# A change to a kernel

A Trainium2 kernel in raw Bass. Each change is traced through the code before it is run; then its result is given, and at the end why.

## The inputs

From the reference program:

~~~python
D_MODEL = 1024
BATCH = 1
SEQ = 256
DEPTH = 2
N_MIXERS = 2
N_CONV_LAYERS = (DEPTH + 1) // 2
N_ATTN_LAYERS = DEPTH // 2
D_FF = 2816
CONV_WIDTH = 3
HEAD_DIM = 64
N_HEADS = D_MODEL // HEAD_DIM
DILATION_GROUPS = ((128, 1), (512, 4), (2048, 16))
N_GROUPS = len(DILATION_GROUPS)
BLOCK = 128
N_BUCKETS = 32
MAX_EXACT = N_BUCKETS // 2
MAX_DISTANCE = 2048
RMS_EPS = 1e-6
NEG_INF = -1e30
DEPTH_2 = 1
RET_HEADS = 4
RET_DK = 128
RET_DV = D_MODEL // RET_HEADS
GDN_HEADS = 4
GDN_DK = 128
GDN_DV = D_MODEL // GDN_HEADS
CHUNK = 64
CONV_K = 4
N_GROUPS_2 = 4
EXPERTS_PER_GROUP = 4
TOP_K = 2
D_FF_EXPERT = 512
ROPE_BASE = 10000.0
NORM_EPS = 1e-6
L2_EPS = 1e-6
N_MOD = 6
RET_QK = RET_HEADS * RET_DK
RET_V = RET_HEADS * RET_DV
GDN_QK = GDN_HEADS * GDN_DK
GDN_V = GDN_HEADS * GDN_DV
IN_WIDTHS = (RET_QK, RET_QK, RET_V, RET_V, GDN_QK, GDN_QK, GDN_V, GDN_V, GDN_HEADS, GDN_HEADS, D_MODEL, D_MODEL)
D_IN = sum(IN_WIDTHS)
F32 = jnp.float32
_drawn_inputs = setup_inputs
def setup_inputs(seed=0):
    out = dict(first_inputs(seed))
    for name, value in second_inputs(seed + 1).items():
        if name != "x":
            out[name + "_2"] = value
    return out
def setup_inputs(seed=0):
    import zlib
    import numpy as np
    out = dict(_drawn_inputs(seed))
    spreads = {}
    factors = {'attn_q_gain': 7.848,
     'attn_k_gain': 7.566,
     'mod_b_2': 4.138,
     'norm_mix_w_2': 8.0,
     'gdn_a_log_2': 4.455,
     'gdn_dt_bias_2': 3.543,
     'gdn_norm_w_2': 8.0,
     'norm_ffn_w_2': 8.0,
     'b_group_2': 8.0,
     'b_router_2': 33.427}
    for name, (base, spread) in spreads.items():
        noise = np.random.default_rng([zlib.crc32(name.encode()), seed]).standard_normal(out[name].shape)
        drawn = base * np.exp(spread * noise) if base else spread * noise
        out[name] = jnp.asarray(drawn.astype(out[name].dtype))
    for name, factor in factors.items():
        out[name] = (out[name] * factor).astype(out[name].dtype)
    return out
~~~

## The kernel

This version passes the check below. Parts that the changes do not touch are left out, as marked.

~~~python
from contextlib import ExitStack
import numpy as np
import concourse.bass as bass
from concourse import mybir
F32 = mybir.dt.float32
F32R = mybir.dt.float32r
ALU = mybir.AluOpType
ACT = mybir.ActivationFunctionType
AX_X = mybir.AxisListType.X
P = 128
T = 256
TT = T // P
D = 1024
KT = D // P
D_FF = 2816
STEP_F = 256
N_FFN = D_FF // STEP_F
EXPERTS, D_EXP = 16, 512
N_MOE = EXPERTS * D_EXP // STEP_F
GROUPS, EPG = 4, 4
HEADS, DH = 16, 64
# ... lines 22 to 24 left out
RH, DK, DV = 4, 128, 256
# ... lines 26 to 31 left out
U_FFN = 3 * N_FFN
U_CONV, U_ATT, U_MIX, U_OUT = 12, 36, 32, 4
U0 = {}
_at = 0
for _name, _n in (("ffn0", U_FFN), ("conv", U_CONV), ("conv_out", U_OUT), ("ffn1", U_FFN), ("ffn2", U_FFN),
                  ("att", U_ATT), ("att_out", U_OUT), ("ffn3", U_FFN), ("mix", U_MIX), ("mix_out", U_OUT),
                  ("moe", 3 * N_MOE)):
    U0[_name] = _at
    _at += _n
COL = {}
_at = 0
for _name, _n in (("ffn1", 16), ("mix", 16), ("ffn2", 16), ("conv", 24), ("nmix2", 8), ("nffn2", 8), ("c", 8),
                  ("qgain", 3), ("kgain", 3)):
    COL[_name] = _at
    _at += _n
ROWS_A = _at
for _name, _n in (("modb", 48), ("taps", 64)):
    COL[_name] = _at
    _at += _n
ROWS_B = _at - ROWS_A
N_COLS = _at
RQ, RK, RV, RG, GQKV, GZ, GA, GATE_A, GATE_B = 0, 512, 1024, 2048, 3072, 5120, 6144, 6152, 7176
D_IN = 8200
CHUNKS = (("rq", RQ), ("rk", RK), ("rv0", RV), ("rv1", RV + 512),
# ... lines 56 to 62 stand in the diff
    with ExitStack() as ctx:
        sems = {}
        ORDER = {
            "mix_scalar": (("gd_abs", 1), ("gd_exp", 2), ("gd_beta", 1), ("ret_qkT", 4), ("ret_ss", 8), ("ret_rms", 1), ("gd_tok0", 4),
                           ("gd_sq", 2), ("gd_rms", 1), ("gd_egc", 2), ("gd_decay", 2), ("gd_qkT", 4), ("gd_at_copy", 2),
                           ("gd_qkT2", 2), ("gd_qg_copy", 1), ("gd_y_copy", 2 * (LEVELS - 1)), ("gd_u_copy0", 2), ("gd_w_copy", 1),
# ... lines 69 to 78 left out
        for counter, steps in ORDER.items():
            done = 0
            for name, n in steps:
                AT[name], COUNTER[name] = done, counter
                done += n
        def S(name):
            name = COUNTER.get(name, name)
            if name not in sems:
                sems[name] = ctx.enter_context(nc.semaphore(name))
            return sems[name]
# ... lines 89 to 99 left out
        cols = sb("cols", [P, N_COLS])
        ident = sb("ident", [P, P])
        ones = sb("ones", [P, P])
# ... lines 103 to 107 left out
        modcol = sb("modcol", [P, 4, KT])
        cs = sb("cs", [P, KT])
        amix = sb("amix", [P, 2, KT])
        ps = ctx.enter_context(nc.psum_tensor("ps", [P, 8, 512], F32))
        GU = [(0, 1), (2, 3)]
        ACC = [4, 5, 6, 7]
# ... lines 114 to 121 left out
        with ExitStack() as sc:
            rows_a, rows_b = sb("rows_a", [P, P], F32, sc), sb("rows_b", [P, P], F32, sc)
            FM = ffn_memory(sc, "ffn")
# ... lines 125 to 130 left out
            mod_acc = sb("modacc", [P, 4, 512], F32, sc)
        with ExitStack() as sc:
            y_hi = sb("y_hi", [P, KT, T], F32R, sc)
            y_lo = sb("y_lo", [P, KT, T], F32R, sc)
            c_sb = sb("c_sb", [P, 2, T], F32, sc)
# ... lines 136 to 155 left out
        part = [w16[:, i * 1024:i * 1024 + 1024].rearrange("p (t n) -> p t n", t=TT) for i in range(4)]
        stage, sqr, qnorm = part[0:2], part[2], [part[3], qnorm1]
        att_o = xn
        gate_row = sb("gate_row", [P, 2, D])
        with ExitStack() as sc:
            FM3 = ffn_memory(sc, "ffn3")
            mod_raw3 = [sb(f"modraw3{i}", [P, 4, 512], F32, sc) for i in range(2)]
            mod_part3 = sb("modpart3", [P, 512], F32, sc)
            mod_acc3 = sb("modacc3", [P, 4, 512], F32, sc)
            modb_row = sb("modb_row", [1, 2, D], F32, sc)
# ... lines 166 to 209 left out
        with ExitStack() as sc:
            FMM = ffn_memory(sc, "moe")
# ... lines 212 to 222 left out
            sel = sb("sel", [EXPERTS, EXPERTS, P], F32, sc)
            now = sb("now", [P, D], F32, sc)
            moe_g = sb("moe_g", [P, TT, D], F32, sc)
        def load_unit(sp, u, halves, it=None, per=0):
            if u >= RAW:
# ... lines 228 to 240 stand in the diff
        def pe_wait_unit(pe, u, it=None, per=0):
            pe.wait_ge(S("lo_ready"), u + 1 if it is None else it * per + (u + 1))
        def wait_used(eng, u, it=None, per=0):
            eng.wait_ge(S("pair_used"), u + 1 if it is None else it * per + (u + 1))
        def warm(n, bank):
            for _ in range(n):
                nc.tensor.matmul(ps[:, bank, 0:P], ident[:, :], ones[:, :], start=True, stop=True, skip_group_check=True)
        def product(dst, w_hi, w_lo, x_hi, x_lo, start, stop):
            nc.tensor.matmul(dst, w_hi, x_hi, start=start, stop=False, skip_group_check=True)
            nc.tensor.matmul(dst, w_hi, x_lo, start=False, stop=False, skip_group_check=True)
            return nc.tensor.matmul(dst, w_lo, x_hi, start=False, stop=stop, skip_group_check=True)
        def out_unit(pe, u, o_hi, o_lo, k0, first, last, it=None, per=0):
# ... lines 253 to 255 left out
            order = [(k, t) for t in range(TT) for k in range(2)] if last else [(k, t) for k in range(2) for t in range(TT)]
            for k, t in order:
                for n in range(2):
                    ts, ns = slice(t * P, t * P + P), slice(n * 512, n * 512 + 512)
                    last_mm = product(ps[:, ACC[2 * t + n], :], o_hi[:, k0 + k, ts], o_lo[:, k0 + k, ts],
                                      w_hi[:, k, ns], w_lo[:, k, ns], first and k == 0, last and k == 1)
                if last and (k, t) == (1, 0):
                    last_mm.then_inc(S("acc_tile0"), 1)
            last_mm.then_inc(S("pair_used"), 1)
        def tok_unit(pe, u, half, banks, turn=None):
# ... lines 266 to 268 left out
            for k in range(4):
                kk = 4 * half + k
                wait_pair(pe, turn, kk)
                for t in range(TT):
                    ts = slice(t * P, t * P + P)
                    last = product(ps[:, banks[t], :], xT_hi[:, kk, ts], xT_lo[:, kk, ts], w_hi[:, k, :],
                                   w_lo[:, k, :], kk == 0, kk == KT - 1)
            last.then_inc(S("pair_used"), 1)
        def feat_unit(pe, u, bank, turn=None):
            pe_wait_unit(pe, u)
            w_hi = hi[u % SPLIT][:, :].rearrange("p (k n) -> p k n", k=KT)
            w_lo = lo[u % SPLIT][:, :].rearrange("p (k n) -> p k n", k=KT)
            for k in range(KT):
                wait_pair(pe, turn, k)
                for f in range(2):
                    fs = slice(f * P, f * P + P)
                    last = product(ps[:, bank, f * T:f * T + T], w_hi[:, k, fs], w_lo[:, k, fs], xT_hi[:, k, :],
                                   xT_lo[:, k, :], k == 0 and f == 0, k == KT - 1)
            last.then_inc(S("pair_used"), 1)
# ... lines 288 to 290 left out
        def norm_act(act, n):
# ... lines 292 to 294 left out
            for t in range(TT):
                if n:
                    act.wait_ge(S("h_ready"), 2 * n - 1 + t)
# ... lines 298 to 300 left out
                act.wait_ge(S("norm_sq"), 2 * n + t + 1)
                nc.scalar.activation(rms[:, t:t + 1], ssq[:, t:t + 1], ACT.Sqrt, bias=eps[:, 0:1], scale=1.0 / D).then_inc(S("norm_rms"), 1)
        def norm_dve(dve, n):
            for t in range(TT):
                dve.wait_ge(S("norm_rms"), 2 * n + t + 1)
# ... lines 306 to 323 stand in the diff
                    ins = nc.scalar.activation(val[:, k, :], src, ACT.Identity, scale=scale[:, k:k + 1],
                                               bias=0.0 if shift is None else shift[:, k:k + 1])
                ins.then_inc(S("turned_val"), 1)
        def turn_dve(dve, n):
            for k in range(0, KT, 2):
# ... lines 329 to 333 left out
        def wait_pair(pe, n, k):
            if n is not None and k % 2 == 0:
                pe.wait_ge(S("xT_ready"), KT // 2 * n + k // 2 + 1)
        class Ffn:
            def __init__(self, u0, base, n, mem, experts=False, mod=None):
                self.u0, self.base, self.n, self.mem, self.experts, self.mod = u0, base, n, mem, experts, mod
                self.peel = 3 if n % 2 else 2
                self.loops = (n - self.peel) // 2
            def ab(self, j):
                return self.u0 + (3 * j - 1 if j else 0)
            def out(self, j):
                return self.u0 + 3 * j + (4 if j < self.n - 1 else 2)
# ... lines 346 to 352 left out
        def ffn_sp(sp, f, w_in, w_out, mod_src=None, mod_ring=None, mod_n=0):
# ... lines 354 to 378 left out
            def step(i, it):
# ... lines 380 to 383 left out
                if f.mod is not None and it is not None:
                    b = i - f.peel
                    sp.wait_ge(S(f"mod_free{b}"), it + mod_n * 4)
                    vec = MOD_PAIR[f.mod]
                    src = mod_src.rearrange("o (k p) n -> p (o k) n", p=P)[:, 4 * b:4 * b + 4, :]
                    for v in range(2):
                        sp.dma_start(mod_ring[b][:, :, v * 256:v * 256 + 256],
                                     src[:, :, bass.ds(it * 256 + vec[v] * D, 256)]).then_inc(S(f"mod_loaded{b}"), 16)
            ffn_loop(sp, f, step)
            load_out(f.n - 1, None)
        def ffn_act(act, f):
# ... lines 395 to 401 left out
            def hidden(j, it):
# ... lines 403 to 405 left out
                if J >= 2:
                    act.wait_ge(S("prod_ready"), J - 1 if it is None else it * 2 + (J - 1))
                nc.scalar.activation(m["silu"][b][:, :], ps[:, GU[b][0], :], ACT.Silu).then_inc(S("silu_ready"), 1)
                act.wait_ge(S("prod_ready"), J + 1 if it is None else it * 2 + (J + 1))
# ... lines 410 to 416 left out
        def ffn_dve(dve, f, mod_ring=None, mod_part=None, mod_acc=None, mod_n=0):
            m = f.mem
            def modulation(i, it):
                b = i - f.peel
                dve.wait_ge(S(f"mod_loaded{b}"), it * 32 + (mod_n * 128 + 32))
                for k in range(4):
# ... lines 423 to 430 left out
                    else:
                        dst = mod_part[:, :] if kk < KT - 1 else mod_acc[:, bass.ds(it, 1), :].rearrange("p a n -> p (a n)")
                        ins = nc.vector.scalar_tensor_tensor(dst, src, cs[:, kk:kk + 1], mod_part[:, :], ALU.mult, ALU.add)
# ... lines 434 to 442 left out
            def hidden(j, it):
                b = j % 2
                J = f.base + j
                dve.wait_ge(S("silu_ready"), J + 1 if it is None else it * 2 + (J + 1))
                if J >= 2:
                    dve.wait_ge(S("hid_lo"), J - 1 if it is None else it * 2 + (J - 1))
                ins = nc.vector.tensor_tensor(m["prod"][b][:, :], m["silu"][b][:, :], ps[:, GU[b][1], :], ALU.mult)
                if f.experts:
                    ins.then_inc(S("prod_raw"), 1)
                    dve.wait_ge(S("prod_raw"), j + 1 if it is None else it * 2 + (j + 1))
# ... lines 453 to 455 left out
                    ins = nc.vector.tensor_tensor(pv, pv, wv, ALU.mult)
                ins.then_inc(S("prod_ready"), 1)
                dve.wait_ge(S("hid_hi"), J + 1 if it is None else it * 2 + (J + 1))
# ... lines 459 to 466 left out
        def ffn_pe(pe, f, turn=None):
            m = f.mem
            def step(i, it):
                b = i % 2
                if i >= 2:
                    J = f.base + i
                    pe.wait_ge(S("prod_ready"), J - 1 if it is None else it * 2 + (J - 1))
                for half in range(2):
# ... lines 475 to 478 left out
                    for k in range(4):
                        kk = 4 * half + k
                        wait_pair(pe, turn if i == 0 else None, kk)
                        for g in range(2):
                            for ft in range(2):
                                cs_ = slice(g * 256 + ft * P, g * 256 + ft * P + P)
                                last = product(ps[:, GU[b][g], ft * T:ft * T + T], w_hi[:, k, cs_], w_lo[:, k, cs_],
                                               xT_hi[:, kk, :], xT_lo[:, kk, :], kk == 0 and ft == 0, kk == KT - 1)
                    last.then_inc(S("pair_used"), 1)
                if i:
                    output(i - 1, it)
            def output(j, it):
                J = f.base + j
                pe.wait_ge(S("hid_lo"), J + 1 if it is None else it * 2 + (J + 1))
# ... lines 493 to 495 left out
        LAST_OUT = [U0["ffn0"] + U_FFN - 1, U0["conv_out"] + U_OUT - 1, U0["ffn1"] + U_FFN - 1, U0["ffn2"] + U_FFN - 1,
                    U0["att_out"] + U_OUT - 1, U0["ffn3"] + U_FFN - 1, U0["mix_out"] + U_OUT - 1, U0["moe"] + 3 * N_MOE - 1]
        def wait_acc(eng, last_unit, t):
            if t == 0:
                eng.wait_ge(S("acc_tile0"), LAST_OUT.index(last_unit) + 1)
            else:
                wait_used(eng, last_unit)
        def add_to_h(dve, last_unit, factor):
            for t in range(TT):
                wait_acc(dve, last_unit, t)
                for n in range(2):
                    hs = h[:, t, n * 512:n * 512 + 512]
                    ins = nc.vector.scalar_tensor_tensor(hs, ps[:, ACC[2 * t + n], :], factor, hs, ALU.mult, ALU.add)
                ins.then_inc(S("h_ready"), 1)
        F0 = Ffn(U0["ffn0"], 0, N_FFN, FM, mod=0)
        F1 = Ffn(U0["ffn1"], N_FFN, N_FFN, FM, mod=1)
        F2 = Ffn(U0["ffn2"], 2 * N_FFN, N_FFN, FM)
        F3 = Ffn(U0["ffn3"], 3 * N_FFN, N_FFN, FM3, mod=3)
        FE = Ffn(U0["moe"], 4 * N_FFN, N_MOE, FMM, experts=True)
        def mod_cols_pe(pe, n):
            pe.wait_ge(S("mod_free1"), 4 * (n + 1))
# ... lines 517 to 530 stand in the diff
            nc.vector.scalar_tensor_tensor(amix[:, n, :], modcol[:, 2 * n + 1, :], 1.0, cols[:, b:b + KT], ALU.add,
                                           ALU.mult).then_inc(S("mod_scale"), 1)
        def gates_sp(sp):
            sp.wait_ge(S("h_ready"), 10)
            for v in range(2):
                vec = MOD_PAIR[3][v]
                sp.dma_start(modb_row[:, v, :], a["mod_b"][:, vec * D:vec * D + D]).then_inc(S("gate_bias"), 16)
# ... lines 538 to 544 stand in the diff
            dve.wait_ge(S("mod_free1"), 12)
            for c in range(4):
                part = mod_acc3[0:1, c, :].rearrange("p (v n) -> p v n", v=2)
                nc.vector.tensor_tensor(part, part, modb_row[0:1, :, c * 256:c * 256 + 256], ALU.add).then_inc(S("gate_part"), 1)
# ... lines 549 to 555 stand in the diff
            for t in range(TT):
                wait_acc(dve, last_unit, t)
                for c in range(2):
                    nc.vector.tensor_tensor(tmp[:, t, c * 512:c * 512 + 512], ps[:, ACC[2 * t + c], :],
                                            gate_row[:, v, c * 512:c * 512 + 512], ALU.mult).then_inc(S("gated"), 1)
                dve.wait_ge(S("gated"), 4 * n + 2 * t + 2)
                nc.vector.tensor_tensor(h[:, t, :], h[:, t, :], tmp[:, t, :], ALU.add).then_inc(S("h_ready"), 1)
        def out_sp(sp, u0, w):
            src = w.rearrange("(k p) n -> p k n", p=P)
            for m in range(U_OUT):
                load_unit(sp, u0 + m, halves_k(u0 + m, src[:, 2 * m:2 * m + 2, :], 2))
        def out_act(act, u0):
            for m in range(U_OUT):
                round_unit(act, u0 + m)
        def out_dve(dve, u0):
            for m in range(U_OUT):
                split_unit(dve, u0 + m)
        def out_pe(pe, u0, o_hi, o_lo, turn=None):
# ... lines 574 to 580 stand in the diff
                for part in range(3):
                    u = U0["conv"] + 3 * i + part
                    c = part * D + i * 256
                    load_unit(sp, u, halves_k(u, src[:, :, c:c + 256], KT))
            out_sp(sp, U0["conv_out"], a["conv_w_out"].rearrange("o k n -> (o k) n"))
        def conv_pe(pe, n):
            for i in range(4):
# ... lines 588 to 594 stand in the diff
                out_unit(pe, U0["conv_out"] + m, y_hi, y_lo, 2 * m, m == 0, m == U_OUT - 1)
        def conv_act(act):
            def copy(i):
# ... lines 598 to 604 stand in the diff
                    round_unit(act, U0["conv"] + 3 * i + part)
                    if i and part == 1:
                        copy(i - 1)
            for m in range(U_OUT):
                round_unit(act, U0["conv_out"] + m)
                if m == 1:
                    copy(3)
        def conv_dve(dve):
            nc.vector.memset(vpad[:, :, 0:2], 0.0).then_inc(S("conv_pad"), 1)
            dve.wait_ge(S("conv_pad"), 1)
# ... lines 615 to 621 stand in the diff
                    if lag:
                        dve.wait_ge(S("conv_lag"), 6 * i + 2 * lag)
                    for f in range(2):
                        w = cols[:, COL["conv"] + lag * KT + 2 * i + f:COL["conv"] + lag * KT + 2 * i + f + 1]
                        v = vpad[:, f, 2 - lag:2 - lag + T]
                        if lag == 0:
                            ins = nc.vector.tensor_scalar(cacc[:, f, :], v, w, None, ALU.mult)
                        else:
# ... lines 630 to 636 stand in the diff
                dve.wait_ge(S("conv_hi"), i + 1)
                nc.vector.tensor_tensor(y_lo[:, 2 * i:2 * i + 2, :], yval[:, :, :],
                                        y_hi[:, 2 * i:2 * i + 2, :].bitcast(F32), ALU.subtract).then_inc(S("conv_lo"), 1)
            for i in range(4):
                for part in range(3):
                    split_unit(dve, U0["conv"] + 3 * i + part)
                    if i and part == 1:
                        mix(i - 1)
            for m in range(U_OUT):
# ... lines 646 to 651 stand in the diff
            return ch % 6 < 4
        def qk_index(ch):
            return 4 * (ch // 6) + min(ch % 6, 4)
        def att_sp(sp):
            src = a["attn_w_qkv"].rearrange("o (k p) n -> p (o k) n", p=P)
            for ch in range(NCH):
                for half in range(2):
                    u = U0["att"] + 2 * ch + half
                    load_unit(sp, u, halves_k(u, src[:, 4 * half:4 * half + 4, ch * 512:ch * 512 + 512], 4))
            out_sp(sp, U0["att_out"], a["attn_w_out"].rearrange("o k n -> (o k) n"))
        BIAS_PARTS = 12
        def bias_pool(pool):
# ... lines 664 to 666 left out
            pool.wait_ge(S("bias_masked"), 1)
# ... lines 668 to 675 left out
        def bias_dve(dve):
            dve.wait_ge(S("bias_mm"), 1)
            dve.wait_ge(S("bias_in"), 48)
            nc.vector.tensor_tensor(bvec[:, :], ps[0:ATT_G * HEADS, 5, 0:DIST], bmask[:, :], ALU.add).then_inc(S("bias_masked"), 1)
# ... lines 680 to 688 left out
        def att_pe(pe, n):
            def turn(ch):
# ... lines 691 to 694 left out
                for pr in range(4):
                    for t in range(TT):
                        last = nc.tensor.transpose(ps[:, 4 + 2 * (q % 2) + pr // 2, (pr % 2) * T + t * P:(pr % 2) * T + t * P + P],
                                                   qnorm[q % 2][:, t, pr * P:pr * P + P], ident[:, :])
                last.then_inc(S("qk_turned"), 1)
# ... lines 700 to 709 left out
            LOG, PT, O = {0: 2, 1: 0}, {0: 5, 1: 3}, {0: 6, 1: 7}
            def scores(s):
# ... lines 712 to 715 left out
                for g in range(ATT_G):
                    c = g * w
                    last = nc.tensor.matmul(ps[:, LOG[t] + c // 512, c % 512:c % 512 + w], qT[r:r + DH, g, pr, t * P:t * P + P],
                                            kT[r:r + DH, g, pr, 0:w], start=True, stop=True, skip_group_check=True)
                last.then_inc(S("att_score"), 1)
            def turn_probs(s):
# ... lines 722 to 725 left out
                for c in range(ATT_G * (t + 1)):
                    last = nc.tensor.transpose(ps[:, PT[t] + c // 4, (c % 4) * P:(c % 4) * P + P], prob[t][s // 2 % 2][:, c * P:c * P + P], ident[:, :])
                last.then_inc(S("att_turned"), 1)
            def values(s):
# ... lines 730 to 734 left out
                for g in range(ATT_G):
                    for b in range(nb):
                        c = g * nb + b
                        last = nc.tensor.matmul(ps[:, O[t], (hd % 8) * DH:(hd % 8) * DH + DH], probT[t][:, c * P:c * P + P],
                                                vt[:, g, b, hd * DH:hd * DH + DH], start=(c == 0), stop=(c == ATT_G * nb - 1),
                                                skip_group_check=True)
                last.then_inc(S("att_value"), 1)
# ... lines 742 to 797 left out
        def att_dve(dve, n):
            def norm(ch):
# ... lines 800 to 803 left out
                nc.vector.tensor_reduce(hss[:, :], sqr[:, :, :].rearrange("p t (h d) -> p (t h) d", d=DH), AX_X,
                                        ALU.add).then_inc(S("qk_ss"), 1)
# ... lines 806 to 814 left out
            def evac(ch):
# ... lines 816 to 819 left out
                for half in range(2):
                    k0 = 4 * (c % 2) + 2 * half
                    nc.vector.tensor_scalar(dst[:, g, k0:k0 + 2, :].rearrange("p k t -> p (k t)"), ps[:, 4 + 2 * (q % 2) + half, :],
                                            cols[:, gain:gain + 1], None, ALU.mult).then_inc(S("qk_evac"), 1)
# ... lines 824 to 831 left out
            def logits(s):
# ... lines 833 to 839 left out
                nc.vector.tensor_tensor_reduce(prob[t][hd % 2][:, :].rearrange("p (g w) -> p g w", g=ATT_G),
                                               src.rearrange("p (g w) -> p g w", g=ATT_G), bt[hd % 2][:, :, T - w:T],
                                               1.0, -3.0e38, ALU.add, ALU.max, amax[:, s % 4:s % 4 + 1]).then_inc(S("att_logit"), 1)
                dve.wait_ge(S("att_logit"), s + 1)
                nc.vector.tensor_scalar(namax[:, s % 4:s % 4 + 1], amax[:, s % 4:s % 4 + 1], -1.0, None, ALU.mult).then_inc(S("att_nmax"), 1)
            def half_out(hf):
                dve.wait_ge(S("att_value"), 16 * (hf + 1))
                hs = slice(8 * hf, 8 * hf + 8)
                nc.vector.reciprocal(arec[:, :, hs], asum[:, :, hs]).then_inc(S("att_rec"), 1)
                dve.wait_ge(S("att_rec"), hf + 1)
                for t in range(TT):
                    ins = nc.vector.tensor_tensor(att_o[:, t, hf * 512:hf * 512 + 512].rearrange("p (h d) -> p h d", d=DH),
# ... lines 852 to 890 left out
        def mix_pool(pool):
            pool.wait_ge(S("h_ready"), 12)
# ... lines 893 to 912 left out
        def const_wait(eng):
            eng.wait_ge(S("mix_const"), 160)
        CB2 = 4
        def mix_proj_pe(pe, n):
            pe.wait_ge(S("wab_lo"), 1)
            for t in range(TT):
                for k in range(KT):
                    wait_pair(pe, None if t else n, k)
                    ts = slice(t * P, t * P + P)
                    last = product(ps[:, 4, t * 8:t * 8 + 8], xT_hi[:, k, ts], xT_lo[:, k, ts], wab_hi[:, k, :], wab_lo[:, k, :],
                                   t == 0 and k == 0, k == KT - 1)
            last.then_inc(S("gab_mm"), 1)
# ... lines 925 to 935 left out
        def mix_proj_act(act):
            const_wait(act)
            nc.scalar.activation(wab_hi[:, :, :], wab[:, :, :], ACT.Copy).then_inc(S("wab_hi"), 1)
            def copy(m):
                wait_used(act, U0["mix"] + m)
# ... lines 941 to 955 left out
            def post(c):
                kind = CHUNKS[c][0]
                half = int(kind[2]) if len(kind) == 3 else 0
                hs = slice(half * 512, half * 512 + 512)
# ... lines 960 to 979 left out
        def mix_proj_dve(dve):
# ... lines 981 to 983 left out
            def conv(m):
# ... lines 985 to 987 left out
                for tap in range(GDN_TAPS):
                    if tap:
                        dve.wait_ge(S("gc_tap"), 6 * m + 2 * tap)
                    for f in range(2):
# ... lines 992 to 995 left out
                        else:
                            ins = nc.vector.scalar_tensor_tensor(cacc2[:, f, :], x, w, cacc2[:, f, :], ALU.mult, ALU.add)
# ... lines 998 to 1024 left out
        RO = {0: (0, 1), 1: (2, 3)}
        def ret_pe(pe):
            for x in range(2):
                pe.wait_ge(S("rope_done"), 2 * x + 2)
                src = rot[:, x * 1024:x * 1024 + 1024].rearrange("p (t h d) -> p t h d", t=TT, h=RH)
                for hd in range(RH):
                    for t in range(TT):
                        c = (hd % 2) * T + t * P
                        last = nc.tensor.transpose(ps[:, 2 * x + hd // 2, c:c + P], src[:, t, hd, :], ident[:, :])
                last.then_inc(S("ret_turned"), 1)
            pe.wait_ge(S("ret_qkT"), AT["ret_qkT"] + 4)
            for hd in range(RH):
                q, k = qrT[:, 0, hd, :], qrT[:, 1, hd, :]
                nc.tensor.matmul(ps[:, 4 + hd, 0:T], k[:, 0:P], q, start=True, stop=True, skip_group_check=True)
                nc.tensor.matmul(ps[:, 4 + hd, T:T + P], k[:, P:T], q[:, P:T], start=True, stop=True,
                                 skip_group_check=True).then_inc(S("ret_score"), 1)
            for hd in range(RH):
# ... lines 1042 to 1046 left out
                last = nc.tensor.matmul(ps[:, RO[1][hd // 2], c:c + DV], sT[:, hd, T:T + P], rv[:, 1, v], start=False, stop=True, skip_group_check=True)
# ... lines 1048 to 1076 left out
        def ret_dve(dve):
            for x in range(2):
# ... lines 1079 to 1081 left out
                for c in range(2):
                    for i in range(2):
                        if x or c:
                            dve.wait_ge(S("rope_done"), 2 * x + c)
                        for t in range(TT):
                            ins = nc.vector.tensor_tensor(rtmp[:, i, t, :, :], src[:, t, :, i, :],
# ... lines 1088 to 1100 left out
        def gdn_pe(pe):
            def heads(fn):
                for hd in range(RH):
                    last = fn(hd, slice(hd * P, hd * P + P))
# ... lines 1105 to 1119 left out
            for t in range(TT):
                heads(lambda hd, c: nc.tensor.matmul(ps[:, 5 + t, c], ldB[:, t, hd, :], tri[:, :], start=True, stop=True,
                                                     skip_group_check=True)).then_inc(S("gd_gb"), 1)
# ... lines 1123 to 1130 left out
            for t in range(TT):
                ts = slice(t * P, t * P + P)
                heads(lambda hd, c: nc.tensor.matmul(ps[:, t, c], gT[:, 1, hd, ts], gT[:, 1, hd, ts], start=True, stop=True,
                                                     skip_group_check=True)).then_inc(S("gd_kk"), 1)
            for t in range(TT):
                ts = slice(t * P, t * P + P)
                heads(lambda hd, c: nc.tensor.matmul(ps[:, 2 + t, c], gT[:, 0, hd, ts], gT[:, 1, hd, ts], start=True, stop=True,
                                                     skip_group_check=True)).then_inc(S("gd_qk"), 1)
# ... lines 1139 to 1151 left out
            for lv in range(1, LEVELS):
                for t in range(TT):
# ... lines 1154 to 1156 left out
                    heads(lambda hd, c: nc.tensor.matmul(ps[:, t, c], lvl[lv % 2][:, t, hd, :], inv[:, t, hd, :], start=True, stop=True,
                                                         skip_group_check=True)).then_inc(S("gd_y"), 1)
                for t in range(TT):
                    pe.wait_ge(S("gd_y_copy"), AT["gd_y_copy"] + 2 * (lv - 1) + t + 1)
                    heads(lambda hd, c: nc.tensor.matmul(ps[:, 2 + t, c], invT[:, t, hd, :], ybuf[:, t, hd, :], start=True, stop=True,
                                                         skip_group_check=True))
                    heads(lambda hd, c: nc.tensor.matmul(ps[:, 4 + t, c], ybuf[:, t, hd, :], invT[:, t, hd, :], start=True, stop=True,
                                                         skip_group_check=True)).then_inc(S("gd_ty"), 1)
# ... lines 1165 to 1173 left out
            heads(lambda hd, c: nc.tensor.matmul(ps[:, 4, c], gqk[:, 1, 1, hd, :], invT[:, 1, hd, :], start=True, stop=True,
                                                 skip_group_check=True)).then_inc(S("gd_w"), 1)
# ... lines 1176 to 1256 left out
        def gdn_dve(dve):
            dve.wait_ge(S("gab_mm"), 1)
            for t in range(TT):
                nc.vector.tensor_tensor(th(GX)[:, t, :], ps[:, 4, t * 8:t * 8 + 4], row(DTB, 4), ALU.add).then_inc(S("gd_x"), 1)
            steps = [0]
            def then(ins):
                steps[0] += 1
                ins.then_inc(S("gd_small"), 1)
                dve.wait_ge(S("gd_small"), AT["gd_small"] + steps[0])
# ... lines 1266 to 1278 left out
        def gdn_dve2(dve):
# ... lines 1280 to 1286 left out
            for t in range(TT):
                dve.wait_ge(S("gd_sq"), AT["gd_sq"] + t + 1)
                nc.vector.tensor_reduce(sm[:, QSS0 + t, :], (inv, invT)[t][:, :, :, :].rearrange("p t h n -> p (t h) n"), AX_X,
                                        ALU.add).then_inc(S("gd_ss"), 1)
# ... lines 1291 to 1345 left out
            for m in (inv, invT):
                for t in range(TT):
                    nc.vector.scalar_tensor_tensor(m[:, t, :, :], m[:, t, :, :], -1.0, eye, ALU.mult, ALU.add).then_inc(S("gd_inv0"), 1)
# ... lines 1349 to 1369 left out
            for t in range(TT):
                nc.vector.tensor_tensor(gr[:, t, :], gr[:, t, :], gg[:, t, :], ALU.add).then_inc(S("merged"), 1)
# ... lines 1372 to 1377 left out
        def moe_pool(pool):
            pool.wait_ge(S("h_ready"), 14)
# ... lines 1380 to 1398 left out
        def router_pe(pe, n):
            pe.wait_ge(S("rw_lo"), 1)
            for t in range(TT):
                for k in range(KT):
                    wait_pair(pe, None if t else n, k)
                    ts = slice(t * P, t * P + P)
                    last = product(ps[:, 7, t * 20:t * 20 + 20], xT_hi[:, k, ts], xT_lo[:, k, ts], rw_hi[:, k, :], rw_lo[:, k, :],
                                   t == 0 and k == 0, k == KT - 1)
            last.then_inc(S("rt_mm"), 1)
            pe.wait_ge(S("comb_ready"), 2)
            for t in range(TT):
                last = nc.tensor.transpose(ps[0:EXPERTS, 6, t * P:t * P + P], comb[:, t, :], ident[:, :])
            last.then_inc(S("comb_turned"), 1)
            pe.wait_ge(S("combT_ready"), 1)
            for e in range(EXPERTS):
                last = nc.tensor.matmul(ps[:, e // 2, (e % 2) * T:(e % 2) * T + T], sel[:, e, :], combT[:, :], start=True, stop=True,
                                        skip_group_check=True)
            last.then_inc(S("comb_bcast"), 1)
# ... lines 1417 to 1422 left out
        def router_dve2(dve):
            steps = [0]
            def then(ins):
                steps[0] += 1
                ins.then_inc(S("rt_step"), 1)
                dve.wait_ge(S("rt_step"), steps[0])
# ... lines 1429 to 1477 left out
        def _(sp):
            sp.dma_start(h[:, :, :], a["x"].rearrange("o (t p) d -> p (o t) d", p=P)).then_inc(S("x_loaded"), 16)
# ... lines 1480 to 1489 left out
            for dst, src in tables:
                sp.dma_start(dst, src).then_inc(S("tables"), 16)
# ... lines 1492 to 1500 left out
            ffn_sp(sp, F3, v1[1], v2[1], a["mod_w"], mod_raw3, 2)
            mix_sp(sp)
            ffn_sp(sp, FE, [a["w_gate"].rearrange("o g e k f -> (o g e) k f"), a["w_up"].rearrange("o g e k f -> (o g e) k f")],
                   a["w_down"].rearrange("o g e f n -> (o g e f) n"))
            for t in range(TT):
                sp.wait_ge(S("out_ready"), t + 1)
                sp.dma_start(out.rearrange("o (t p) d -> t p (o d)", p=P)[t], moe_g[:, t, :]).then_inc(S("stored"), 16)
            sp.wait_ge(S("stored"), 32)
        @block.gpsimd
        def _(pool):
            nc.gpsimd.memset(eps[:, :], EPS).then_inc(S("eps_set"), 1)
            nc.gpsimd.memset(ones[:, :], 1.0).then_inc(S("ones_set"), 1)
# ... lines 1513 to 1515 left out
            moe_pool(pool)
        @block.scalar
        def _(act):
            norm_act(act, 0)
            act.wait_ge(S("cols_ready"), 2)
# ... lines 1521 to 1551 stand in the diff
            router_act2(act)
            ffn_act(act, FE)
            norm_act(act, 8)
        @block.vector
        def _(dve):
            norm_dve(dve, 0)
            dve.wait_ge(S("tables_turned"), 2)
            nc.vector.tensor_copy(cols[:, 0:ROWS_A], ps[:, 6, 0:ROWS_A]).then_inc(S("cols_copied"), 1)
            nc.vector.tensor_copy(cols[:, ROWS_A:N_COLS], ps[:, 7, 0:ROWS_B]).then_inc(S("cols_copied"), 1)
            dve.wait_ge(S("cols_copied"), 2)
            g = cols[:, COL["qgain"]:COL["qgain"] + ATT_G]
            nc.vector.tensor_scalar(g, g, DH ** -0.5, None, ALU.mult).then_inc(S("cols_ready"), 2)
            bias_dve(dve)
            turn_dve(dve, 0)
# ... lines 1566 to 1584 stand in the diff
            att_dve(dve, 4)
            norm_dve(dve, 5)
# ... lines 1587 to 1592 stand in the diff
            mix_proj_dve(dve)
            gdn_dve(dve)
            ret_dve(dve)
            gdn_dve2(dve)
            turn_dve(dve, 8)
            out_dve(dve, U0["mix_out"])
            add_gated(dve, U0["mix_out"] + 3, 0, gv_flat, 0)
# ... lines 1600 to 1603 left out
            ffn_dve(dve, FE)
            add_gated(dve, FE.out(N_MOE - 1), 1, moe_g, 1)
# ... lines 1606 to 1608 left out
                dve.wait_ge(S("norm_rstd"), 17 + t)
                nc.vector.scalar_tensor_tensor(moe_g[:, t, :], h[:, t, :], rstd[:, t:t + 1], now[:, :], ALU.mult,
                                               ALU.mult).then_inc(S("out_ready"), 1)
        @block.tensor
        def _(pe):
            pe.wait_ge(S("tables"), 16 * N_TABLES)
# ... lines 1615 to 1643 stand in the diff
            turn_pe(pe, 8, gr, "merged", (1, 2))
            warm(BRIDGE_TURN, 7)
            out_pe(pe, U0["mix_out"], xT_hi, xT_lo, 8)
            turn_norm(7, 9)
            router_pe(pe, 9)
            ffn_pe(pe, FE)
# ... lines 1650 to 1705 left out
~~~

## The check

Each version is built for the chip and then run in the instruction-level simulator with its race detector on. The run must end, and the outputs must be finite and agree with the reference within bounds. A version can fail by a data race, a semaphore race, a deadlock, NaN or inf, wrong values, a read of memory that it has not written, or a refusal by the build. The simulator fills memory that was never written with NaN and refuses most reads of bytes that still belong to an earlier tile.

## Change 1, to the kernel above

~~~diff
--- before.py
+++ after.py
@@ -56,7 +56,7 @@
           ("rg0", RG), ("ga0", GATE_A), ("rg1", RG + 512), ("ga1", GATE_A + 512),
           ("gz0", GZ), ("gb0", GATE_B), ("gz1", GZ + 512), ("gb1", GATE_B + 512))
 MOD_PAIR = {0: (0, 1), 1: (3, 4), 3: (2, 5)}
-BRIDGE_NORM, BRIDGE_TURN, BRIDGE_ATT = 16, 10, 12
+BRIDGE_NORM, BRIDGE_TURN, BRIDGE_ATT = 12, 6, 12
 LEVELS = 7
 DIST = 384
 def build(nc, a, out):
@@ -228,13 +228,26 @@
                 sp.wait_ge(S("lo_ready"), u - RAW + 1 if it is None else it * per + (u - RAW + 1))
             for dst, src in halves:
                 sp.dma_start(dst, src).then_inc(S(f"raw_loaded{u % RAW}"), 16)
+        done = set()
+        def round_ahead(act, first):
+            for u in (first, first + 1):
+                round_unit(act, u)
+                done.add(("a", u))
+        def split_ahead(dve, first):
+            for u in (first, first + 1):
+                split_unit(dve, u)
+                done.add(("s", u))
         def round_unit(act, u, it=None, per=0):
+            if it is None and ("a", u) in done:
+                return
             landed = 32 * (u // RAW + 1)
             act.wait_ge(S(f"raw_loaded{u % RAW}"), landed if it is None else it * (32 * per // RAW) + landed)
             if u >= SPLIT:
                 act.wait_ge(S("pair_used"), u - SPLIT + 1 if it is None else it * per + (u - SPLIT + 1))
             nc.scalar.activation(hi[u % SPLIT][:, :], raw[u % RAW][:, :], ACT.Copy).then_inc(S("hi_ready"), 1)
         def split_unit(dve, u, it=None, per=0):
+            if it is None and ("s", u) in done:
+                return
             dve.wait_ge(S("hi_ready"), u + 1 if it is None else it * per + (u + 1))
             nc.vector.tensor_tensor(lo[u % SPLIT][:, :], raw[u % RAW][:, :], hi[u % SPLIT][:, :].bitcast(F32),
                                     ALU.subtract).then_inc(S("lo_ready"), 1)
@@ -306,18 +319,19 @@
                 nc.vector.reciprocal(rstd[:, t:t + 1], rms[:, t:t + 1]).then_inc(S("norm_rstd"), 1)
                 dve.wait_ge(S("norm_rstd"), 2 * n + t + 1)
                 nc.vector.tensor_scalar(xn[:, t, :], h[:, t, :], rstd[:, t:t + 1], None, ALU.mult).then_inc(S("norm_x"), 1)
+        TURN_BANK = {n: 0 if n in (5, 7, 8) else 4 for n in range(10)}
         def turn_pe(pe, n, src, ready, counts):
             for t in range(TT):
                 pe.wait_ge(S(ready), AT.get(ready, 0) + counts[t])
                 for k in range(KT):
-                    ins = nc.tensor.transpose(ps[:, k // 2, (k % 2) * T + t * P:(k % 2) * T + t * P + P],
+                    ins = nc.tensor.transpose(ps[:, TURN_BANK[n] + k // 2, (k % 2) * T + t * P:(k % 2) * T + t * P + P],
                                               src[:, t, k * P:k * P + P], ident[:, :])
                     if t == TT - 1:
                         ins.then_inc(S("turned"), 1)
         def turn_act(act, n, scale, shift):
             for k in range(KT):
                 act.wait_ge(S("turned"), KT * n + 2 * (k // 2) + 2)
-                src = ps[:, k // 2, (k % 2) * T:(k % 2) * T + T]
+                src = ps[:, TURN_BANK[n] + k // 2, (k % 2) * T:(k % 2) * T + T]
                 if scale is None:
                     ins = nc.scalar.activation(val[:, k, :], src, ACT.Copy)
                 else:
@@ -517,14 +531,14 @@
             for v in range(2):
                 for k in range(KT):
                     c = v * 256 + (k % 2) * P
-                    last = nc.tensor.matmul(ps[:, 0, v * KT + k:v * KT + k + 1], mod_acc[:, k // 2, c:c + P], ones[:, 0:1],
+                    last = nc.tensor.matmul(ps[:, 3, v * KT + k:v * KT + k + 1], mod_acc[:, k // 2, c:c + P], ones[:, 0:1],
                                             start=(v == 0 and k == 0), stop=True, skip_group_check=True)
             last.then_inc(S("mod_turned"), 1)
         def mod_cols_dve(dve, n):
             dve.wait_ge(S("mod_turned"), n + 1)
             for v in range(2):
                 b = COL["modb"] + MOD_PAIR[n][v] * KT
-                nc.vector.tensor_tensor(modcol[:, 2 * n + v, :], ps[:, 0, v * KT:v * KT + KT], cols[:, b:b + KT],
+                nc.vector.tensor_tensor(modcol[:, 2 * n + v, :], ps[:, 3, v * KT:v * KT + KT], cols[:, b:b + KT],
                                         ALU.add).then_inc(S("mod_cols"), 1)
             dve.wait_ge(S("mod_cols"), 2 * n + 2)
             b = COL[("nmix2", "nffn2")[n]]
@@ -538,7 +552,7 @@
         def gates_pe(pe):
             pe.wait_ge(S("gate_part"), 4)
             for c in range(4):
-                last = nc.tensor.matmul(ps[:, c, :], ones[:, :], mod_acc3[:, c, :], start=True, stop=True)
+                last = nc.tensor.matmul(ps[:, ACC[c], :], ones[:, :], mod_acc3[:, c, :], start=True, stop=True)
             last.then_inc(S("gate_sum"), 1)
         def gates_dve(dve):
             dve.wait_ge(S("gate_bias"), 32)
@@ -549,7 +563,7 @@
         def gates_act(act):
             act.wait_ge(S("gate_sum"), 1)
             for c in range(4):
-                nc.scalar.activation(gate_row[:, :, c * 256:c * 256 + 256], ps[:, c, :].rearrange("p (v n) -> p v n", v=2),
+                nc.scalar.activation(gate_row[:, :, c * 256:c * 256 + 256], ps[:, ACC[c], :].rearrange("p (v n) -> p v n", v=2),
                                      ACT.Copy).then_inc(S("gate_row"), 1)
         def add_gated(dve, last_unit, v, tmp, n):
             dve.wait_ge(S("gate_row"), 4)
@@ -574,7 +588,7 @@
             for m in range(U_OUT):
                 wait_pair(pe, turn, 2 * m)
                 out_unit(pe, u0 + m, o_hi, o_lo, 2 * m, m == 0, m == U_OUT - 1)
-        CB = [(4, 5, 6), (0, 1, 2)]
+        CB = [(0, 1, 2), (3, 4, 5), (6, 7, 0), (1, 2, 3)]
         def conv_sp(sp):
             src = a["conv_w_in"].rearrange("o (k p) n -> p (o k) n", p=P)
             for i in range(4):
@@ -588,7 +602,7 @@
                 if i >= 2:
                     pe.wait_ge(S("conv_y"), i - 1)
                 for part in range(3):
-                    feat_unit(pe, U0["conv"] + 3 * i + part, CB[i % 2][part], n if i == part == 0 else None)
+                    feat_unit(pe, U0["conv"] + 3 * i + part, CB[i][part], n if i == part == 0 else None)
             pe.wait_ge(S("conv_y"), 3)
             for m in range(U_OUT):
                 pe.wait_ge(S("conv_lo"), m + 1)
@@ -598,7 +612,7 @@
                 wait_used(act, U0["conv"] + 3 * i + 1)
                 if i:
                     act.wait_ge(S("conv_v"), i)
-                nc.scalar.activation(c_sb[:, :, :].rearrange("p f t -> p (f t)"), ps[:, CB[i % 2][1], :],
+                nc.scalar.activation(c_sb[:, :, :].rearrange("p f t -> p (f t)"), ps[:, CB[i][1], :],
                                      ACT.Copy).then_inc(S("conv_c"), 1)
             for i in range(4):
                 for part in range(3):
@@ -615,7 +629,7 @@
             def mix(i):
                 wait_used(dve, U0["conv"] + 3 * i + 2)
                 dve.wait_ge(S("conv_c"), i + 1)
-                bank = ps[:, CB[i % 2][2], :].rearrange("p (f t) -> p f t", f=2)
+                bank = ps[:, CB[i][2], :].rearrange("p (f t) -> p f t", f=2)
                 nc.vector.tensor_tensor(vpad[:, :, 2:T + 2], c_sb[:, :, :], bank, ALU.mult).then_inc(S("conv_v"), 1)
                 dve.wait_ge(S("conv_v"), i + 1)
                 for lag in range(CONV_TAPS):
@@ -630,7 +644,7 @@
                             ins = nc.vector.scalar_tensor_tensor(cacc[:, f, :], v, w, cacc[:, f, :], ALU.mult, ALU.add)
                         ins.then_inc(S("conv_lag"), 1)
                 dve.wait_ge(S("conv_lag"), 6 * i + 6)
-                bank = ps[:, CB[i % 2][0], :].rearrange("p (f t) -> p f t", f=2)
+                bank = ps[:, CB[i][0], :].rearrange("p (f t) -> p f t", f=2)
                 nc.vector.tensor_tensor(yval[:, :, :], cacc[:, :, :], bank, ALU.mult).then_inc(S("conv_y"), 1)
                 dve.wait_ge(S("conv_y"), i + 1)
                 nc.vector.tensor_copy(y_hi[:, 2 * i:2 * i + 2, :], yval[:, :, :]).then_inc(S("conv_hi"), 1)
@@ -646,6 +660,7 @@
                 split_unit(dve, U0["conv_out"] + m)
                 if m == 1:
                     mix(3)
+            split_ahead(dve, U0["ffn1"])
             add_to_h(dve, U0["conv_out"] + 3, 1.0)
         NCH = 6 * ATT_G
         def is_qk(ch):
@@ -1521,31 +1536,38 @@
             nc.scalar.activation(cs[:, :], cols[:, COL["c"]:COL["c"] + KT], ACT.Silu).then_inc(S("cs_ready"), 1)
             turn_act(act, 0, cols[:, COL["ffn1"]:COL["ffn1"] + KT], None)
             ffn_act(act, F0)
+            round_ahead(act, U0["conv"])
             norm_act(act, 1)
             turn_act(act, 1, cols[:, COL["mix"]:COL["mix"] + KT], None)
             conv_act(act)
+            round_ahead(act, U0["ffn1"])
             norm_act(act, 2)
             turn_act(act, 2, cols[:, COL["ffn2"]:COL["ffn2"] + KT], None)
             ffn_act(act, F1)
+            round_ahead(act, U0["ffn2"])
             norm_act(act, 3)
             turn_act(act, 3, cols[:, COL["ffn1"] + KT:COL["ffn1"] + 2 * KT], None)
             ffn_act(act, F2)
+            round_ahead(act, U0["att"])
             norm_act(act, 4)
             turn_act(act, 4, cols[:, COL["mix"] + KT:COL["mix"] + 2 * KT], None)
             att_act(act, 4)
+            round_ahead(act, U0["ffn3"])
             norm_act(act, 5)
             turn_act(act, 6, cols[:, COL["ffn2"] + KT:COL["ffn2"] + 2 * KT], None)
             ffn_act(act, F3)
-            gates_act(act)
+            round_ahead(act, U0["mix"])
             norm_act(act, 6)
             act.wait_ge(S("mod_scale"), 2)
             turn_act(act, 7, amix[:, 0, :], modcol[:, 0, :])
+            gates_act(act)
             mix_proj_act(act)
             gdn_act(act)
             ret_act(act)
             gdn_act2(act)
             turn_act(act, 8, None, None)
             out_act(act, U0["mix_out"])
+            round_ahead(act, U0["moe"])
             norm_act(act, 7)
             turn_act(act, 9, amix[:, 1, :], modcol[:, 2, :])
             router_act(act)
@@ -1566,19 +1588,22 @@
             dve.wait_ge(S("cs_ready"), 1)
             dve.wait_ge(S("cols_ready"), 2)
             ffn_dve(dve, F0, mod_raw, mod_part, mod_acc, 0)
+            split_ahead(dve, U0["conv"])
             add_to_h(dve, F0.out(N_FFN - 1), 0.5)
-            mod_cols_dve(dve, 0)
             norm_dve(dve, 1)
             turn_dve(dve, 1)
+            mod_cols_dve(dve, 0)
             conv_dve(dve)
             norm_dve(dve, 2)
             turn_dve(dve, 2)
             ffn_dve(dve, F1, mod_raw, mod_part, mod_acc, 1)
+            split_ahead(dve, U0["ffn2"])
             add_to_h(dve, F1.out(N_FFN - 1), 0.5)
-            mod_cols_dve(dve, 1)
             norm_dve(dve, 3)
             turn_dve(dve, 3)
+            mod_cols_dve(dve, 1)
             ffn_dve(dve, F2)
+            split_ahead(dve, U0["att"])
             add_to_h(dve, F2.out(N_FFN - 1), 0.5)
             norm_dve(dve, 4)
             turn_dve(dve, 4)
@@ -1587,6 +1612,7 @@
             turn_dve(dve, 6)
             ffn_dve(dve, F3, mod_raw3, mod_part3, mod_acc3, 2)
             gates_dve(dve)
+            split_ahead(dve, U0["mix"])
             add_to_h(dve, F3.out(N_FFN - 1), 0.5)
             norm_dve(dve, 6)
             turn_dve(dve, 7)
@@ -1615,29 +1641,27 @@
             pe.wait_ge(S("ones_set"), 1)
             nc.tensor.transpose(ps[:, 6, 0:ROWS_A], rows_a[0:ROWS_A, :], ident[0:ROWS_A, 0:ROWS_A]).then_inc(S("tables_turned"), 1)
             nc.tensor.transpose(ps[:, 7, 0:ROWS_B], rows_b[0:ROWS_B, :], ident[0:ROWS_B, 0:ROWS_B]).then_inc(S("tables_turned"), 1)
-            def turn_norm(n, k, bridge=BRIDGE_NORM):
-                warm(bridge, 3)
+            def turn_norm(n, k, then=lambda: warm(BRIDGE_TURN, 3)):
+                warm(BRIDGE_NORM, 3)
                 turn_pe(pe, k, xn, "norm_x", (2 * n + 1, 2 * n + 2))
-                warm(BRIDGE_TURN, 7)
+                then()
             bias_pe(pe)
             pe.wait_ge(S("cols_copied"), 2)
+            pe.wait_ge(S("bias_masked"), 1)
             turn_norm(0, 0)
             ffn_pe(pe, F0, 0)
             pe.wait_ge(S("bias_out"), 16 * BIAS_PARTS)
-            mod_cols_pe(pe, 0)
-            turn_norm(1, 1)
+            turn_norm(1, 1, then=lambda: mod_cols_pe(pe, 0))
             conv_pe(pe, 1)
             turn_norm(2, 2)
             ffn_pe(pe, F1, 2)
-            mod_cols_pe(pe, 1)
-            turn_norm(3, 3)
+            turn_norm(3, 3, then=lambda: mod_cols_pe(pe, 1))
             ffn_pe(pe, F2, 3)
             turn_norm(4, 4)
             att_pe(pe, 4)
             turn_norm(5, 6)
             ffn_pe(pe, F3, 6)
-            gates_pe(pe)
-            turn_norm(6, 7, 0)
+            turn_norm(6, 7, then=lambda: gates_pe(pe))
             mix_proj_pe(pe, 7)
             ret_pe(pe)
             gdn_pe(pe)
~~~

### Trace

1. The hunks in order.
- Bridges shrink from 16/10 to 12/6.
- `done`, `round_ahead` and `split_ahead` are added, and `round_unit`/`split_unit` skip units already done.
- `TURN_BANK` moves turns 0–4, 6 and 9 to banks 4–7. Turns 5, 7 and 8 stay in 0–3.
- `mod_cols` moves from bank 0 to bank 3.
- Gates move from banks 0–3 to `ACC` (4–7).
- `CB` becomes four triples, indexed by `i`.
- DVE splits two ffn1 units before the conv add.
- ACT gains seven `round_ahead` calls, and `gates_act` moves after turn 7.
- DVE gains splits ahead for conv, ffn2, att and mix, and `mod_cols_dve` moves after the turns.
- PE gains a `bias_masked` wait. `mod_cols_pe` and `gates_pe` run after the turn transposes.

2. Can rounding ahead deadlock? Conv starts at unit 33. `round_unit` of 34 waits `pair_used >= 34-SPLIT+1`. `SPLIT` is left out; with 2 slots that is 33, reached when PE finishes unit 32, the last F0 output. That output needs `hid_lo`, which the preceding `ffn_dve` gives, and no norm. DVE then waits `hi_ready` 34 and 35, which ACT gives before `norm_act`. The cycle does not form. The same holds for ffn1, ffn2 and att.

3. ffn3 and moe are rounded ahead with no printed split ahead. `ffn_dve` splits them later, still in unit order, and `hi_ready` is a running count, so the early rounds only satisfy waits sooner. ACT's two rounds need the preceding output units, which PE computes without ACT's norm.

4. Is any unit counted twice or skipped? An FFN's step 0 uses `ab(0)=u0` and `u0+1`, both peeled with `it=None`. `ab(1)=u0+2` is outside `done`. Keys `"a"` and `"s"` are separate per engine. The earlier integer `done` serves only the finished ORDER loop, and `S` does not read it. Counts stay exact.

5. Turn 0 uses banks 4–7. Banks 6 and 7 held the tables, closed by `cols_copied >= 2`. Bank 5 held the bias, read by the instruction that increments `bias_masked`, and the new wait covers it. `bias_dve` precedes `turn_dve(0)` and needs `bias_mm` from the earlier `bias_pe`, so the wait can be met.

6. Turns 1, 2, 3, 4 and 6 overwrite ACC. `add_to_h` for t=1 reads banks 6 and 7, while PE's t=0 transposes wait only `norm_x >= 2n+1`. That increment is on a DVE instruction issued after both adds, and the Trainium skill's PSUM page calls the VectorE queue strict FIFO with updates fired on completion. The bank is therefore free.

7. FFN output then overwrites 4–7 while ACT may read a turn? `output(0)` waits `hid_lo`, which follows ACT's SiLU, issued after `turn_act`. Ordered. The GU banks 0–3 are disjoint from this turn. Warm matmuls in bank 3 come after the last `hid_lo` wait, past DVE's last `prod` read.

8. `mod_cols_pe(0)` writes bank 3 after turn 1, and DVE reads it after `turn_dve(1)`. Conv i=0 uses (0,1,2). Conv i=1 part 0 writes bank 3 with no `conv_y` wait. It does wait for `lo_ready` of unit 33+3, whose split lies in `conv_dve`, after `mod_cols_dve`; the ahead split covers only 33 and 34. Closed.
For n=1, F2 step 0 writes 0 and 1. Step 1 writes 2 and 3 and needs unit u0+2, split after `mod_cols_dve(1)`. Closed too.

9. Conv banks. At i=1, (3,4,5): turn 1's reads ended when i=0 waited all `xT_ready` pairs. At i=2, (6,7,0): `conv_y >= 1` means mix(0) read bank 0. At i=3, (1,2,3): `conv_y >= 2` frees mix(0)'s 1 and 2 (copy(0) through `conv_c`) and mix(1)'s 3. Outputs to 4–7 wait `conv_y >= 3`, so mix(1) and mix(2) are done. mix(3) reads 1–3, and warm on bank 3 follows `conv_lo >= 4`. No collision.

10. Does a later `mod_acc` read meet conv's memory, which belongs to the next stack scope? DVE writes follow `mod_turned`. ACT's first `c_sb` write waits for conv unit 34 used, after `mod_cols_pe` on PE. Closed. SP could reach F1's `mod_raw` loads earlier, but those come in the looped steps from i=3, well beyond two extra units; `RAW` is left out.

11. Gates: turn 7 uses 0–3 and `gates_pe` uses 4–7, free after add_to_h through `norm_x`. ACT does turn 7, then reads 4–7, then writes `wab_hi`. PE's first bank 4 product waits `wab_lo`. Its producer is left out, but the split into `wab_lo` naturally needs `wab_hi`. DVE's `gate_part` precedes its mix splits, so no cycle appears.

12. `mod_acc3` is now read after turn 7, and mix memory may reuse it. `mix_pool` waits `h_ready` 12, which never ordered `gates_pe` before either; its further waits are left out. Whether `mix_sp` holds back unit loads until `h_ready` 12 is also left out; that would block `split_ahead(mix)`.

13. Attention: q/k transposes use 4–7 after a whole chunk has consumed turn 4. The projection bank choice is left out.

14. Turn 9 occupies 4–7, while `router_pe` writes bank 7 after only pair 0. Could ACT still be reading bank 7 for k=6? PE first waits `rw_lo`. Its making is left out. If `router_act`, which follows `turn_act(9)`, makes `rw_hi`, as `mix_proj_act` makes `wab_hi`, the order holds. Later bank 6 and the broadcast over 0–7 follow `comb_ready`.

15. Printed lines close every new bank reuse except the router's. The riskiest access is PE's bank 7 write under turn 9, closed by `pe.wait_ge(S("rw_lo"), 1)` if its source is on ACT after the turn. Second is `split_ahead(mix)` against hidden SP waits. No fault follows from printed lines, so the forecast is a pass, with doubt left for those two.

Verdict before the run: it passes the check (chance of passing: 75 in 100).

### Result

The version passed the check.

## Why change 1 passed

A near version failed with a data race:

~~~text
PsumBankConflict: PSUM bank conflict (core 0): Activation READ(ps) and the earlier PE WRITE(ps) both use PSUM bank 0, partitions 0-31, and nothing orders them: the earlier instruction is PE instruction #7700 and engine Activation is only synchronized with PE instructions through #7693.
Prior Instruction I-9966 :  PE Matmult wait:S[gate_part]>=4 out=[dt.float32@ps_set:[[4096, 128], [1, 512]]] in=[dt.float32@modacc3_set:[[2048, 128], [1, 512]], dt.float32@ones_set:[[128, 128], [1, 128]]] start_tensor_calc=True stop_tensor_calc=True tile_size=(128, 128) tile_position=(0, 0) 
[cut]
~~~

From that version to this one:

~~~diff
--- before.py
+++ after.py
@@ -550,50 +550,8 @@
                 vec = MOD_PAIR[3][v]
                 sp.dma_start(modb_row[:, v, :], a["mod_b"][:, vec * D:vec * D + D]).then_inc(S("gate_bias"), 16)
-        LAST_OUT = [U0["ffn0"] + U_FFN - 1, U0["conv_out"] + U_OUT - 1, U0["ffn1"] + U_FFN - 1, U0["ffn2"] + U_FFN - 1,
-                    U0["att_out"] + U_OUT - 1, U0["ffn3"] + U_FFN - 1, U0["mix_out"] + U_OUT - 1, U0["moe"] + 3 * N_MOE - 1]
-        def wait_acc(eng, last_unit, t):
-            if t == 0:
-                eng.wait_ge(S("acc_tile0"), LAST_OUT.index(last_unit) + 1)
-            else:
-                wait_used(eng, last_unit)
-        def add_to_h(dve, last_unit, factor):
-            for t in range(TT):
-                wait_acc(dve, last_unit, t)
-                for n in range(2):
-                    hs = h[:, t, n * 512:n * 512 + 512]
-                    ins = nc.vector.scalar_tensor_tensor(hs, ps[:, ACC[2 * t + n], :], factor, hs, ALU.mult, ALU.add)
-                ins.then_inc(S("h_ready"), 1)
-        F0 = Ffn(U0["ffn0"], 0, N_FFN, FM, mod=0)
-        F1 = Ffn(U0["ffn1"], N_FFN, N_FFN, FM, mod=1)
-        F2 = Ffn(U0["ffn2"], 2 * N_FFN, N_FFN, FM)
-        F3 = Ffn(U0["ffn3"], 3 * N_FFN, N_FFN, FM3, mod=3)
-        FE = Ffn(U0["moe"], 4 * N_FFN, N_MOE, FMM, experts=True)
-        def mod_cols_pe(pe, n):
-            pe.wait_ge(S("mod_free1"), 4 * (n + 1))
-            for v in range(2):
-                for k in range(KT):
-                    c = v * 256 + (k % 2) * P
-                    last = nc.tensor.matmul(ps[:, 3, v * KT + k:v * KT + k + 1], mod_acc[:, k // 2, c:c + P], ones[:, 0:1],
-                                            start=(v == 0 and k == 0), stop=True, skip_group_check=True)
-            last.then_inc(S("mod_turned"), 1)
-        def mod_cols_dve(dve, n):
-            dve.wait_ge(S("mod_turned"), n + 1)
-            for v in range(2):
-                b = COL["modb"] + MOD_PAIR[n][v] * KT
-                nc.vector.tensor_tensor(modcol[:, 2 * n + v, :], ps[:, 3, v * KT:v * KT + KT], cols[:, b:b + KT],
-                                        ALU.add).then_inc(S("mod_cols"), 1)
-            dve.wait_ge(S("mod_cols"), 2 * n + 2)
-            b = COL[("nmix2", "nffn2")[n]]
-            nc.vector.scalar_tensor_tensor(amix[:, n, :], modcol[:, 2 * n + 1, :], 1.0, cols[:, b:b + KT], ALU.add,
-                                           ALU.mult).then_inc(S("mod_scale"), 1)
-        def gates_sp(sp):
-            sp.wait_ge(S("h_ready"), 10)
-            for v in range(2):
-                vec = MOD_PAIR[3][v]
-                sp.dma_start(modb_row[:, v, :], a["mod_b"][:, vec * D:vec * D + D]).then_inc(S("gate_bias"), 16)
         def gates_pe(pe):
             pe.wait_ge(S("gate_part"), 4)
             for c in range(4):
-                last = nc.tensor.matmul(ps[:, c, :], ones[:, :], mod_acc3[:, c, :], start=True, stop=True)
+                last = nc.tensor.matmul(ps[:, ACC[c], :], ones[:, :], mod_acc3[:, c, :], start=True, stop=True)
             last.then_inc(S("gate_sum"), 1)
         def gates_dve(dve):
@@ -606,5 +564,5 @@
             act.wait_ge(S("gate_sum"), 1)
             for c in range(4):
-                nc.scalar.activation(gate_row[:, :, c * 256:c * 256 + 256], ps[:, c, :].rearrange("p (v n) -> p v n", v=2),
+                nc.scalar.activation(gate_row[:, :, c * 256:c * 256 + 256], ps[:, ACC[c], :].rearrange("p (v n) -> p v n", v=2),
                                      ACT.Copy).then_inc(S("gate_row"), 1)
         def add_gated(dve, last_unit, v, tmp, n):
~~~

The place most easily broken is `turn_norm(6, 7, then=lambda: gates_pe(pe))`. PE now issues the gate matmuls directly after turn 7's transposes. Turn 7 has `TURN_BANK` 0, so it fills banks 0-3, which ACT still has to read in `turn_act(act, 7, ...)`. The only wait in `gates_pe` is `gate_part >= 4`, a DVE count that says nothing of those reads. `gates_act` also comes after turn 7 on ACT.

`ps[:, ACC[c], :]` in `gates_pe` and `gates_act` keeps this right: the gates use banks 4-7. These are already free, because `turn_pe` waited `norm_x`, issued on DVE after `add_to_h` had read them.

The near version wrote `ps[:, c, :]`. Its message names the PE matmul by `gate_part` and `modacc3`, on bank 0. The ACT read is not named and is likely turn 7's first. The numbers fit: that read waits for the second of eight counted transposes. If it is #7693, six more follow and the first gate matmul is #7700.

The deciding rule comes from the message: two engines' accesses to one PSUM bank and partitions must be ordered. The Trainium skill's PSUM page agrees, by bank and quadrant. In the kernel before the change the banks were also 0-3, but `gates_pe` came before `turn_norm(6, 7, 0)` and `gates_act` before turn 7.

On a chip. No chip run of this version is shown, and a pass in the simulator leaves that open.

The trace in hindsight. The forecast was right. Step 11 decided it: "turn 7 uses 0–3 and `gates_pe` uses 4–7", with the latter free through `norm_x`. It did not spell out that no wait holds the gate matmuls behind ACT's turn reads.

Step 15 is false in "Printed lines close every new bank reuse except the router's". Step 11's bank 4 reuse also rests on the left-out producer of `wab_lo`, and step 13's bank choice is left out.

Steps 2, 10, 11, 12, 13 and 14 leaned on left-out lines or values. In the simulator the pass settles the doubts over `split_ahead(dve, U0["mix"])`, `mod_acc3`, `wab_lo` and `rw_lo`: no hang and no race was reported.

To carry over. When a PE block is moved to run right after transposes that another engine still has to read, compare its PSUM banks with theirs, and check whether its waits cover those reads or only its own inputs.
